# A change to a kernel

A Trainium2 kernel in raw Bass. Each change is traced through the code before it is run; then its result is given, and at the end why.

## The inputs

From the reference program:

~~~python
D_MODEL = 1024
BATCH = 1
SEQ = 512
DEPTH = 2
RET_HEADS = 4
RET_DK = 128
RET_DV = 256
RET_CHUNK = 128
SWA_Q_HEADS = 16
SWA_KV_HEADS = 2
SWA_HEAD_DIM = 64
WINDOW = 128
SWA_BLOCK = 128
D_FF = 2816
ROPE_THETA = 10000.0
NORM_EPS = 1e-6
MAX_POS_OFFSET = 1024
N_MOD = 9
RET_QK_WIDTH = RET_HEADS * RET_DK
RET_V_WIDTH = RET_HEADS * RET_DV
SWA_Q_WIDTH = SWA_Q_HEADS * SWA_HEAD_DIM
SWA_KV_WIDTH = SWA_KV_HEADS * SWA_HEAD_DIM
IN_SPLITS = (RET_QK_WIDTH, RET_QK_WIDTH, RET_V_WIDTH, RET_V_WIDTH, SWA_Q_WIDTH, SWA_KV_WIDTH, SWA_KV_WIDTH, D_MODEL, D_MODEL)
IN_COLS = sum(IN_SPLITS)
kernel_name = 'hybrid_retention_swa_macaron_adaln'
_drawn_inputs = setup_inputs
def setup_inputs(seed: int = 0) -> dict:
    key = jax.random.key(seed)
    ks = jax.random.split(key, 20)
    f32 = jnp.float32
    def dense(k, shape, fan_in, mult=1.0):
        return jax.random.normal(k, shape, f32) * (mult * fan_in ** -0.5)
    def gains(k, shape):
        return 1.0 + 0.05 * jax.random.normal(k, shape, f32)
    x = jax.random.normal(ks[0], (BATCH, SEQ, D_MODEL), f32)
    c = jax.random.normal(ks[1], (BATCH, D_MODEL), f32)
    offset = jax.random.randint(ks[2], (BATCH, 1), 0, MAX_POS_OFFSET, dtype=jnp.int32)
    positions = (offset + jnp.arange(SEQ, dtype=jnp.int32)[None, :]).astype(jnp.int32)
    return {
        'x': x,
        'c': c,
        'positions': positions,
        'norm_ffn1': gains(ks[3], (DEPTH, D_MODEL)),
        'norm_mix': gains(ks[4], (DEPTH, D_MODEL)),
        'norm_ffn2': gains(ks[5], (DEPTH, D_MODEL)),
        'final_norm': gains(ks[6], (D_MODEL,)),
        'w_ada': dense(ks[7], (DEPTH, D_MODEL, N_MOD * D_MODEL), D_MODEL, 0.5),
        'b_ada': 0.02 * jax.random.normal(ks[8], (DEPTH, N_MOD * D_MODEL), f32),
        'ffn1_w_up': dense(ks[9], (DEPTH, D_MODEL, 2 * D_FF), D_MODEL),
        'ffn1_w_down': dense(ks[10], (DEPTH, D_FF, D_MODEL), D_FF),
        'ffn2_w_up': dense(ks[11], (DEPTH, D_MODEL, 2 * D_FF), D_MODEL),
        'ffn2_w_down': dense(ks[12], (DEPTH, D_FF, D_MODEL), D_FF),
        'w_in': dense(ks[13], (DEPTH, D_MODEL, IN_COLS), D_MODEL),
        'sinks': jax.random.normal(ks[14], (DEPTH, SWA_Q_HEADS), f32),
        'w_branch_ret': dense(ks[15], (DEPTH, RET_V_WIDTH, D_MODEL), RET_V_WIDTH),
        'w_branch_swa': dense(ks[16], (DEPTH, SWA_Q_WIDTH, D_MODEL), SWA_Q_WIDTH),
        'w_out': dense(ks[17], (DEPTH, D_MODEL, D_MODEL), D_MODEL),
    }
def setup_inputs(seed=0):
    import zlib
    import numpy as np
    out = dict(_drawn_inputs(seed))
    spreads = {}
    factors = {'norm_ffn1': 5.276, 'norm_mix': 3.673, 'norm_ffn2': 5.129, 'sinks': 38.052}
    for name, (base, spread) in spreads.items():
        noise = np.random.default_rng([zlib.crc32(name.encode()), seed]).standard_normal(out[name].shape)
        drawn = base * np.exp(spread * noise) if base else spread * noise
        out[name] = jnp.asarray(drawn.astype(out[name].dtype))
    for name, factor in factors.items():
        out[name] = (out[name] * factor).astype(out[name].dtype)
    return out
~~~

## The kernel

This version passes the check below. Parts that the changes do not touch are left out, as marked.

~~~python
import numpy as np
import concourse.bass as bass
from concourse import mybir
from contextlib import ExitStack, contextmanager
D, T, DEPTH, P = 1024, 512, 2, 128
FF = 2816
KT = D // P
TT = T // P
FT = FF // P
HALF = FT // 2
RH, DV = 4, 256
QH, HD = 16, 64
EPS = 1e-6
MOD_TILES = 9 * KT
RQ, RK, RG, SQ, SK, SV, GR, GS = 0, 4, 16, 24, 32, 33, 34, 42
RV_COL = 1024
UP_UNIT, DOWN_UNIT = KT * P, HALF * P
HALF_PAIRS = HALF + KT // 2
FFN_PAIRS = 2 * HALF_PAIRS
V_PAIRS = 4
KV_PAIR = FFN_PAIRS
# ... lines 22 to 27 left out
LAYER_PAIRS = FFN2 + FFN_PAIRS
UNGATED = V_PAIRS
# ... lines 30 to 37 stand in the diff
LAYER_SIDES = 1 + 6 * RH
ADDED = KT - 2
H_IN_A = 2 * KT - HALF
LAYER_SHIFTS = 10
LAYER_USED = 2 + (KT - 1) + 2
LAG, SPREAD_AT = 3, 2
# ... lines 44 to 55 left out
K_ID, K_COL = 0, P
K_FOLD = K_COL + 8
K_DECAY = K_FOLD + P
K_MASK = K_DECAY + RH * T
# ... lines 60 to 64 left out
    for col, half in ((0, 64), (2, 32)):
# ... lines 66 to 77 left out
    for half in range(2):
# ... lines 79 to 83 left out
def decoder(nc, x, c, positions, norm_ffn1, norm_mix, norm_ffn2, final_norm, w_ada, b_ada,
            ffn1_w_up, ffn1_w_down, ffn2_w_up, ffn2_w_down, w_in, sinks, w_branch_ret,
            w_branch_swa, w_out, consts, out):
    F, R, I32 = mybir.dt.float32, mybir.dt.float32r, mybir.dt.int32
    ACT, ALU, AX = mybir.ActivationFunctionType, mybir.AluOpType, mybir.AxisListType
    ctx = ExitStack()
    with ctx:
        def sb(name, shape, dtype):
            return ctx.enter_context(nc.sbuf_tensor("sb_" + name, shape, dtype))
        def sem(name):
            return ctx.enter_context(nc.semaphore(name))
        XV = sb("x_or_values", [P, KT, T], F)
        Hhi, Hlo = sb("h_hi", [P, KT, T], R), sb("h_lo", [P, KT, T], R)
        Ahi, Alo = sb("a_hi", [P, 2 * KT, T], R), sb("a_lo", [P, 2 * KT, T], R)
# ... lines 98 to 100 left out
        K = sb("consts", [P, K_ALL], F)
# ... lines 102 to 106 left out
        mod = sb("mod", [P, MOD_TILES], F)
        gain = sb("gain", [P, KT], F)
        half_gate = sb("half_gate", [P, KT], F)
# ... lines 110 to 115 stand in the diff
        squares = view(0, 1024).rearrange("p (s t) -> p s t", s=2)
        square_sum = view(1024, T)
        merged_ret = view(0, 4096).rearrange("p (k t) -> p k t", t=T)
        ada_raw = [view(at, 1024).rearrange("p (k c) -> p k c", c=256) for at in (4096, 5120)]
        ada_acc = view(6144, 256)
# ... lines 121 to 127 stand in the diff
        side, work = view(6400, 512), view(6912, 512)
        tbuf = [view(7424 + 512 * s, 512) for s in range(3)]
        xtok = view(0, 4096).rearrange("p (t d) -> p t d", d=D)
        vec_rows = view(6400, 384).rearrange("p (a c) -> p a c", c=P)
        out_tok = view(0, 4096).rearrange("p (t d) -> p t d", d=D)
        first_raw = [view(at, D) for at in (4096, 5120, 8448)] + [K[:, K_DECAY + D * n:K_DECAY + D * (n + 1)] for n in range(3)] + [
            view(9472, D), view(10496, D), angle_tables[:, 0:D]]
        kept = [[view(D * (2 * p + s), D) if p + s < 2 else angle_tables[:, D:2 * D] for s in range(2)] for p in range(2)]
# ... lines 136 to 147 left out
        ident, ones = K[:, K_ID:K_ID + P], K[:, K_COL + 4:K_COL + 5]
# ... lines 149 to 156 left out
        pA = [ctx.enter_context(nc.psum_tensor(f"ps_proj{s}", [P, T], F)) for s in range(2)]
        pM = ctx.enter_context(nc.psum_tensor("ps_mid", [P, 4, T], F))
        pO = ctx.enter_context(nc.psum_tensor("ps_o", [P, T], F))
        pS = ctx.enter_context(nc.psum_tensor("ps_small", [P, T], F))
        last_banks = [pA[0], pA[1], pO, pS]
        pC, pU = pM[:, 3, :], pM[:, 2, 0:4]
        pair_banks = [pA, [pM[:, 0, :], pM[:, 1, :]], [pM[:, 2, :], pM[:, 3, :]]]
        first_sums = [pS[:, 16:18], pO[:, 0:2]]
        x_spill = nc.dram_tensor("x_spill", [P, KT * T], F, kind="Internal").ap()
        const_in, vec_in, tables_in = sem("const_in"), sem("vec_in"), sem("tables_in")
        x_in, kept_in = [sem(f"x_in{t}") for t in range(TT)], [[sem(f"kept_in{p}{s}") for s in range(2)] for p in range(2)]
# ... lines 168 to 170 left out
        bank_free = [sem("bank_free0"), sem("bank_free1")]
        first_in = [sem(f"first_in{n}") for n in range(2 * KT)]
        first_used, first_step, scale_sum, shift_sum_done, scale_col, scale_mod, first_col, first_mod = (
            sem(n) for n in ("first_used", "first_step", "scale_sum", "shift_sum_done", "scale_col", "scale_mod", "first_col", "first_mod"))
# ... lines 175 to 177 left out
        ada_fold, mod_done = sem("ada_fold"), sem("mod_done")
# ... lines 179 to 181 left out
        sq_ready, sq_used, ss_ready, rstd_ready, rb_ready = sem("sq_ready"), sem("sq_used"), sem("ss_ready"), sem("rstd_ready"), sem("rb_ready")
        gain_ready, gx_hi, gx_lo, h_used = sem("gain_ready"), sem("gx_hi"), sem("gx_lo"), sem("h_used")
        shift_read, shift_made, shift_ps, shift_cols, scaled = sem("shift_read"), sem("shift_made"), sem("shift_ps"), sem("shift_cols"), sem("scaled")
        row_ready = sem("row_ready")
        key_biased, sv_biased, sv_ps = sem("key_biased"), sem("sv_biased"), sem("sv_ps")
        t_ready, split_hi, split_lo = sem("t_ready"), sem("split_hi"), sem("split_lo")
        act_hi, act_lo = sem("act_hi"), sem("act_lo")
# ... lines 189 to 197 left out
        z_ready, y_first, y_last, o_first, o_last, stored = (sem(n) for n in ("z_ready", "y_first", "y_last", "o_first", "o_last", "stored"))
        carrier = {"sp": sem("sp_carrier"), "pool": sem("pool_carrier"), "dve": sem("dve_carrier")}
# ... lines 200 to 210 left out
            def mark(self, ins):
                ins.then_inc(self.sem, 1)
                self.n += 1
                self.made += 1
            def wait(self):
                self.eng.wait_ge(self.sem, self.base + self.n)
            @contextmanager
            def loop(self, first, end, each):
                start, made = self.base + self.n, self.made
                with self.eng.Fori(first, end) as i:
                    self.base, self.n = start + (i - first) * each, 0
                    yield i
                    assert self.made - made == each, self.made - made
                self.made = made + (end - first) * each
                self.base, self.n = start + (end - first) * each, 0
        def pair_no(l, off):
            return l * LAYER_PAIRS + off
        def gated_no(l, off):
            return l * LAYER_GATED + (off if off < V0 else off - UNGATED)
        def job_no(l, q):
            return l * JOBS + q - FIRST_JOBS
        def fold_no(l, n):
            return FOLDS * l + n
        GATE_FOLD, MIX_FOLD, REST_FOLD, NEXT_FOLD = 0, 1, 2, 3
# ... lines 235 to 238 left out
        FFN = (("ffn1", 0), ("ffn2", FFN2))
# ... lines 240 to 276 left out
        def _(sp):
# ... lines 278 to 282 left out
                    sp.sem_inc(carrier["sp"], 1)
                    sp.wait_ge(shift_read, shifts + s + 1)
                if carried:
                    sp.sem_inc(carrier["sp"], 1)
# ... lines 287 to 290 left out
                def up(i, b, carried=False, shifts=None):
                    for s in range(2):
                        load(b, s, up_v[f][l, s, HALF * half + i], carried=carried, shifts=shifts)
# ... lines 294 to 306 left out
            def first_block(n):
                at = D if n < KT else 0
# ... lines 309 to 312 left out
            for n in range(2 * KT):
# ... lines 314 to 320 left out
                if n == KT + TT - 1:
                    for s in range(2):
# ... lines 323 to 333 stand in the diff
            with sp.Fori(0, DEPTH) as l:
                with sp.If(l > 0):
# ... lines 336 to 361 left out
                for first, end in ((0, 4), (4, KT)):
# ... lines 363 to 365 left out
                    if first == 0:
                        sp.wait_ge(split_lo, LAYER_SPLITS * l + NORM_SPLIT["ffn2"])
                        sp.wait_ge(x_out, 16 * (l + 1))
                        sp.dma_start(XV[:, :, :].rearrange("p k t -> p (k t)"), x_spill).then_inc(x_back, 16)
                with sp.Fori(0, KT // 2) as j:
                    for s in range(2):
                        load(pair_no(l, OUT0) + j, s, sq_v["out"][l, 2 * j + s])
# ... lines 373 to 382 stand in the diff
            pool.wait_ge(const_in, 16 * 2)
            pool.wait_ge(vec_in, 16 * (5 + DEPTH))
            pool.tensor_copy(pos_f[:, :], pos_i[:, :]).then_inc(pos_done, 1)
            pool.wait_ge(pos_done, 1)
            pool.wait_ge(unit_done, 2 * HALF + 3)
            angle_tmp = pos_i[:, :].bitcast(F)
            angles(pool, st, 0, cos_r[:, :], sin_r[:, :], angle_tmp).then_inc(ang_done_r, 1)
            pool.wait_ge(ang_done_r, 1)
            angles(pool, st, 2, cos_s[:, :], sin_s[:, :], angle_tmp).then_inc(ang_done_s, 1)
            def add_squares(no, k):
                pool.wait_ge(sq_ready, KT * no + k + 1)
# ... lines 394 to 397 left out
            def shift_products(l, name, b, p, ready, value, between=lambda: None):
# ... lines 399 to 403 left out
                for s in range(2):
# ... lines 405 to 411 left out
                    shift = mod[:, MOD_COL[name]:MOD_COL[name] + KT].unsqueeze(2).broadcast_to([P, KT, P])
                    pool.tensor_tensor(shift_tmp.rearrange("p (k c) -> p k c", c=P), raw[s][:, 0:UP_UNIT].rearrange("p (k c) -> p k c", c=P),
                                       shift, ALU.mult).then_inc(shift_read, 1)
                    pool.wait_ge(shift_read, no + 1)
                    pool.sem_inc(carrier["pool"], 1)
                    for n in (UP_UNIT // 2, UP_UNIT // 4):
                        st.mark(pool.tensor_tensor(shift_tmp[:, 0:n], shift_tmp[:, 0:n], shift_tmp[:, n:2 * n], ALU.add))
# ... lines 419 to 424 stand in the diff
                shift_products(l, "mix", pair_no(l, KV_PAIR), 0, mod_done, fold_no(l, MIX_FOLD) + 2,
                               lambda: add_squares(3 * l + 1, ADDED))
                pool.wait_ge(ss_ready, 3 * l + 2)
                pool.sem_inc(carrier["pool"], 1)
# ... lines 429 to 468 left out
        def _(act):
# ... lines 470 to 496 left out
            def load_job(l, q):
                for s in range(2):
                    act.wait_ge(ada_used, 2 * job_no(l, q) + s + 1)
                    act.dma_start(ada_raw[s], ada_v[l, q, s]).then_inc(ada_in[s], 16)
            def load_next_layers_job(l, n):
                with act.If(l < DEPTH - 1):
                    next_l = nc.s_assert_within(l + 1, 1, DEPTH - 1, skip_runtime_bounds_check_because="the last layer does not come here")
                    for s in range(2):
                        act.wait_ge(ada_used, 2 * job_no(l, JOBS + n) + s + 1)
                        act.dma_start(ada_raw[s], ada_v[next_l, n, s]).then_inc(ada_in[s], 16)
# ... lines 507 to 527 left out
                def gate(p):
                    act.wait_ge(scaled, 4 * l + 2 * f + p + 1)
                    act.wait_ge(bank_free[1], g0 + p + 1)
                    act.activation(side, work, ACT.Silu, bias=shift_col[:, 2 * p:2 * p + 1]).then_inc(bank_free[0], 1)
                def rest(p):
                    act.wait_ge(bank_free[1], g0 + p + 2)
                    act.activation(Ahi[:, p, :], work, ACT.Copy).then_inc(act_hi, 1)
# ... lines 535 to 555 left out
            def ffn(l, f):
                name, first = FFN[f]
                for half in range(2):
# ... lines 559 to 561 left out
                    def up(i, n_next, load=None, split_first=True):
# ... lines 563 to 572 left out
                        act.activation(Ahi[:, i, :], work, ACT.Copy).then_inc(act_hi, 1)
                    if half == 0:
                        if f:
                            first_pairs(l, f, lambda: None)
# ... lines 577 to 593 stand in the diff
                        end = half == 1 and isinstance(j, int) and j > 0
                        for s in range(2):
# ... lines 596 to 599 left out
                            if half == 1:
                                square(3 * l + (3 if f else 1), 2 * j + s, s, bank_free[s], g0 + HALF + j + 2)
                                in_next_layer(act, l, f, lambda: scaled_hi(3 * l + (3 if f else 1), 2 * j + s))
                                if f:
# ... lines 604 to 610 stand in the diff
                    down(KT // 2 - 1, UP_UNIT, None if half else next_job)
# ... lines 612 to 654 left out
            def first_layers_pairs():
# ... lines 656 to 667 stand in the diff
                act.wait_ge(rb_ready, 1)
# ... lines 669 to 690 stand in the diff
                b = pair_no(l, KV_PAIR)
# ... lines 692 to 748 left out
                    def gate(s):
                        act.wait_ge(unit_done, 2 * (b + 2) + s + 3)
                        act.wait_ge(rope_done, rope0 + 4 + 1)
                        if s:
                            act.wait_ge(bank_free[0], g + 2 + 2)
                        act.activation(side, pA[s][:, :], ACT.Tanh, scale=0.5).then_inc(swapped, 1)
# ... lines 755 to 814 left out
        def _(dve):
            st = Steps(dve, dve_step)
            dve.sem_inc(lo_ready, 2)
            for s in range(2):
                dve.sem_inc(bank_free[s], 1)
            for own in (rope_done, mod_done, o_done, act_lo, mg_lo):
# ... lines 821 to 827 stand in the diff
                dve.tensor_tensor(Wlo[s][:, 0:n], raw[s][:, 0:n], Whi[s][:, 0:n].bitcast(F), ALU.subtract).then_inc(lo_ready, 1)
            def ada_sum_job(l, q, slot):
                no = job_no(l, q)
                for k in range(KT):
# ... lines 832 to 836 left out
                    else:
                        ins = dve.scalar_tensor_tensor(ada_acc, ada_raw[s][:, k % 4, :], col, ada_acc, ALU.mult, ALU.add)
# ... lines 839 to 849 left out
            def ada_store(fold, q, n, bias):
                dve.wait_ge(ada_fold, fold + 1)
                for a in range(4):
                    rows = slice(32 * a, 32 * (a + 1))
                    last = dve.tensor_tensor(mod[rows, 2 * q:2 * (q + n)], pC[rows, 0:8 * n].rearrange("p (x a) -> p x a", a=4)[:, :, a],
                                             vcols[rows, bass.ds(64 + bias, 2 * n)], ALU.add)
                last.then_inc(mod_done, 1)
# ... lines 857 to 901 left out
                def gate(p):
                    dve.wait_ge(unit_done, 2 * (b0 + p) + 3)
                    dve.wait_ge(act_lo, a0 + p + 1)
                    dve.tensor_tensor(work, pair_banks[p][0][:, :], rstd_row, ALU.mult).then_inc(scaled, 1)
                def value(p):
                    dve.wait_ge(unit_done, 2 * (b0 + p) + 4)
                    dve.wait_ge(bank_free[0], g0 + p + 2)
                    dve.wait_ge(shift_cols, shift_no(l, name) // 2 + p + 1)
                    st.mark(dve.tensor_tensor(work, pair_banks[p][1][:, :], rstd_row, ALU.mult))
                    st.wait()
                    dve.scalar_tensor_tensor(work, work, shift_col[:, 2 * p + 1:2 * p + 2], side, ALU.add, ALU.mult).then_inc(bank_free[1], 1)
                def rest(p):
                    dve.wait_ge(act_hi, a0 + p + 1)
                    dve.tensor_tensor(Alo[:, p, :], work, Ahi[:, p, :].bitcast(F), ALU.subtract).then_inc(act_lo, 1)
# ... lines 916 to 961 left out
            def ffn(l, f):
                name, first = FFN[f]
                for half in range(2):
# ... lines 965 to 980 left out
                    def own_job(n):
                        n = HALF_JOBS * half + n
                        ada_sum_job(l, FIRST_JOBS + n, n)
                    def next_layers_job(n):
                        with dve.If(l < DEPTH - 1):
                            ada_sum_job(l, JOBS + n, n)
                    if half == 0:
                        if f:
                            first_pairs(l, f)
                        else:
                            with dve.If(l > 0):
# ... lines 992 to 1019 stand in the diff
                    def down(j, n_next):
                        first, end = half == 1 and isinstance(j, int) and j == 0, half == 1 and isinstance(j, int) and j > 0
                        no = 3 * l + (3 if f else 1)
                        for s in range(2):
# ... lines 1024 to 1028 left out
                            if first and s == 0:
# ... lines 1030 to 1033 left out
                                else:
                                    with dve.If(l < DEPTH - 1):
                                        dve.wait_ge(mod_done, fold_no(l, NEXT_FOLD) + 2)
                                        gain_of(next_layer(l), "ffn1", no)
# ... lines 1038 to 1052 stand in the diff
                first = dve.tensor_tensor(work, ps[:, :], cos[:, :], ALU.mult)
                if s is None:
                    st.mark(first)
                else:
                    first.then_inc(bank_free[s], 1)
# ... lines 1058 to 1093 left out
            def first_sum(n, acc, tile, done):
# ... lines 1095 to 1098 left out
                else:
                    dve.wait_ge(first_step, n)
                    ins = dve.scalar_tensor_tensor(acc, tile, col, acc, ALU.mult, ALU.add)
# ... lines 1102 to 1105 left out
            def first_columns(rows, n, at, bank, done, col):
                dve.wait_ge(first_used, done)
                diag = first_diag[:, 0:n * P].rearrange("p (m c) -> p m c", c=P)
                st.mark(dve.tensor_tensor(diag, rows.rearrange("p (m c) -> p m c", c=P), ident.unsqueeze(1).broadcast_to([P, n, P]), ALU.mult))
                st.wait()
                st.mark(dve.reduce_sum(first_red[:, 0:n], diag, AX.X))
                st.wait()
                dve.tensor_tensor(mod[:, at:at + n], first_red[:, 0:n], vcols[:, 64 + at:64 + at + n], ALU.add)
                dve.wait_ge(col, 1)
                return dve.tensor_tensor(mod[:, at + n:at + KT], bank[:, 0:KT - n], vcols[:, 64 + at + n:64 + at + KT], ALU.add)
# ... lines 1116 to 1129 left out
                if k == TT - 1:
                    split_weights(0, 1, UP_UNIT)
# ... lines 1132 to 1139 stand in the diff
            for k in range(3, KT):
                shift_block(k)
            def first_layers_pairs():
                def tile(k):
# ... lines 1144 to 1164 stand in the diff
                tile(1)
                split_weights(2, 0, UP_UNIT)
                dve.wait_ge(first_col, 1)
                dve.tensor_tensor(mod[:, 0:KT], pS[:, 0:KT], vcols[:, 64:64 + KT], ALU.add).then_inc(first_mod, 1)
                dve.wait_ge(first_mod, 1)
# ... lines 1170 to 1179 left out
                lo(4)
                tile(7)
# ... lines 1182 to 1203 stand in the diff
            st.wait()
            dve.sem_inc(dve_step, FIRST_PAIR_STEPS)
            with st.loop(0, DEPTH, LAYER_STEPS) as l:
# ... lines 1207 to 1209 left out
                    norm_tile(l, "mix", k)
# ... lines 1211 to 1217 left out
                dve.wait_ge(rb_ready, 4 * l + NORM_NO["mix"] + 1)
                tile(0)
                copy_shifts(l, "mix", 0)
                tile(1)
# ... lines 1222 to 1229 stand in the diff
                tile(3)
                lo(2)
# ... lines 1232 to 1390 left out
        def _(pe):
# ... lines 1392 to 1412 left out
            for k in range(TT, KT):
                if k == KT - 2:
                    pe.wait_ge(vec_in, 16 * (5 + DEPTH))
                    pe.transpose(pS[:, 0:64], vec_rows[0:64, 0, :], ident[0:64, 0:64])
                    for n in range(DEPTH):
                        last = pe.transpose(pS[:, 64 + MOD_TILES * n:64 + MOD_TILES * (n + 1)], vec_rows[0:MOD_TILES, 1 + n, :],
# ... lines 1419 to 1426 stand in the diff
                        pe.wait_ge(sq_ready, KT * no + KT)
# ... lines 1428 to 1434 stand in the diff
                pe.matmul(bank, Whi[s][:, w], lo, start=False, stop=False)
                return pe.matmul(bank, Wlo[s][:, w], hi, start=False, stop=last)
            def h_tile(k):
# ... lines 1438 to 1443 left out
            def unit(b, g, s, tiles, at=0, n=KT, waits={}, used=(), after={}, bank=None, freed=None):
                start_unit(b, g if freed is None else freed, s)
                bank = pA[s][:, :] if bank is None else bank
                for k in range(n):
                    if k in waits:
                        pe.wait_ge(*waits[k])
                    last = product(bank, s, k, *tiles(at + k), k == 0, k == n - 1)
                    if k in used:
                        last.then_inc(h_used, 1)
                    if k in after:
                        after[k]()
                last.then_inc(unit_done, 1)
            def shift_sums(l, name, p):
                pe.wait_ge(shift_made, shift_no(l, name) + 2 * p + 2)
# ... lines 1458 to 1473 stand in the diff
                pe.matmul(pC[:, 0:8 * n], fold_rows, ada_part[:, 8 * slot:8 * (slot + n)], start=True, stop=True).then_inc(ada_fold, 1)
            def spread_rstd(no, bank, at):
# ... lines 1476 to 1480 left out
            def first_columns(bank, n, acc):
                for m in range(n):
                    last = pe.matmul(bank[:, m:m + 1], acc[:, P * m:P * (m + 1)], ones, start=True, stop=True)
                return last
# ... lines 1485 to 1495 stand in the diff
                pe.wait_ge(scale_sum, 1)
                first_columns(pS[:, 240:240 + KT - SCALE_PE], KT - SCALE_PE, scale_acc).then_inc(scale_col, 1)
                idle(pair_banks[1][0], 3)
# ... lines 1499 to 1515 stand in the diff
                        pe.wait_ge(split_lo, k + 1)
                        last = product(pair_banks[2][0], 0, k, *tile(k), k == 0, k == KT - 1)
                        if k == KT - 1:
                            last.then_inc(unit_done, 1)
                    if k == LAG:
# ... lines 1521 to 1533 stand in the diff
                for half in range(2):
                    b0, g0 = pair_no(l, first + half * HALF_PAIRS), gated_no(l, first + half * HALF_PAIRS)
                    a0 = FT * (2 * l + f) + HALF * half
                    q0 = FIRST_JOBS + HALF_JOBS * half
# ... lines 1538 to 1560 left out
                    def down(j, between=lambda: None):
                        for s in range(2):
                            unit(b0 + HALF + j, g0 + HALF + j, s, a_tile, 0, HALF,
                                 {0: (act_lo, a0 + HALF), HALF - 1: (act_lo, a0 + HALF + 1)})
                            if s == 0:
# ... lines 1566 to 1577 stand in the diff
                            down(j)
# ... lines 1579 to 1598 left out
            def swa_values(no, half):
                for n in range(2):
                    blk = 2 * half + n
                    for kt in range(0 if blk else 1, 2):
                        for a in range(2):
                            at = T * a + 256 * n + P * kt
                            last = pe.matmul(pO[HD * a:HD * (a + 1), P * blk:P * (blk + 1)], sv_cur[:, blk - 1 + kt, :],
                                             probs_t[:, at:at + P], start=(kt == (0 if blk else 1)), stop=(kt == 1))
# ... lines 1607 to 1615 stand in the diff
                    if j == 4:
# ... lines 1617 to 1620 left out
                    pe.wait_ge(lo_ready, 2 * b + s + 3)
# ... lines 1622 to 1629 stand in the diff
                                pe.wait_ge(split_lo, LAYER_SPLITS * l + NORM_SPLIT["mix"] + k + 1)
# ... lines 1631 to 1744 left out
                ffn(l, 1)
# ... lines 1746 to 1758 stand in the diff
                if n == TT - 1:
                    pe.wait_ge(rstd_ready, 4 * DEPTH + 1)
# ... lines 1761 to 1778 left out
~~~

## The check

Each version is built for the chip and then run in the instruction-level simulator with its race detector on. The run must end, and the outputs must be finite and agree with the reference within bounds. A version can fail by a data race, a semaphore race, a deadlock, NaN or inf, wrong values, a read of memory that it has not written, or a refusal by the build. The simulator fills memory that was never written with NaN and refuses most reads of bytes that still belong to an earlier tile. The race detector takes semaphore waits and drains, with what follows from them, as order. Queue order serves between TensorE's matmuls and transposes, except in the row-tile case below; on another engine it does not order a compute instruction's write after an earlier compute instruction's read, whatever the distance. It also counts as data races, when nothing orders them, two engines on one PSUM bank and 32-partition quadrant, reads included; two matmuls from different row tiles of one tiling mode into one bank and quadrant; and two Pool instructions in which different Q7 cores both read or both write the same 16 partitions, the cores being counted from each operand's start partition. A wait on an engine's compute instruction covers its earlier compute instructions. Most reads of SBUF or PSUM bytes last written under another tensor's name are refused, padding included.

## Change 1, to the kernel above

~~~diff
--- before.py
+++ after.py
@@ -30,8 +30,8 @@
 LAYER_GATED = LAYER_PAIRS - UNGATED
 JOBS, FIRST_JOBS = 36, 8
 SCALE_PE, FIRST_BUFS = 4, 9
-HALF_JOBS = (JOBS - FIRST_JOBS) // 2
-GATE_JOBS, MIX_JOBS = HALF - 2, HALF + 4
+HALF_JOBS = HALF + KT // 2 - 2
+GATE_JOBS, MIX_JOBS = HALF - 3, HALF + 5
 FOLDS = 4
 LAYER_SPLITS = 4 * KT
 LAYER_ROPES = 1 + 4 * RH
@@ -110,6 +110,7 @@
         sink = sb("sinks", [P, DEPTH * QH], F)
         sm = sb("small", [P, 128], F)
         scratch = sb("scratch", [P, 12544], F)
+        ada_part = sb("ada_part", [P, 8 * (JOBS - FIRST_JOBS)], F)
         ret_last = sb("ret_last", [P, 2 * P], F)
         def view(at, n):
             return scratch[:, at:at + n]
@@ -121,7 +122,6 @@
         scale_acc, shift_sum = view(6912, (KT - SCALE_PE) * P), view(11520, D)
         first_diag, first_red = view(6400, SCALE_PE * P), view(7936, KT)
         ada_turned = view(8960, 256)
-        ada_part = view(9216, 8 * 28)
         shift_tmp = view(9472, 1024)
         shift_acc = [view(10496 + P * n, P) for n in range(4)]
         rstd_row = view(3584, 512)
@@ -323,11 +323,13 @@
                         load(1, s, up_v[0][0, s, 1])
             sp.wait_ge(xt_ps, 2 * TT)
             sp.wait_ge(ssq_done, TT)
-            for p in range(2):
+            def keep(p):
                 for s in range(2):
                     sp.dma_start(kept[p][s].rearrange("p (k c) -> p k c", c=P), up_v[0][0, s, p]).then_inc(kept_in[p][s], 16)
+            keep(0)
             for s in range(2):
                 load(2, s, up_v[0][0, s, 2])
+            keep(1)
             sp.wait_ge(first_step, 2 * KT - 1)
             sp.wait_ge(first_used, KT)
             tables()
@@ -373,10 +375,10 @@
                 ffn_loads(l, 1, 0)
                 ffn_loads(l, 1, 1)
             for n in range(TT):
-                sp.wait_ge(o_first, n + 1)
-                sp.wait_ge(o_last, n + 1)
-                sp.dma_start(out[0].rearrange("(t p) d -> p t d", p=P)[:, n, :], out_tok[:, n, :]).then_inc(stored, 16)
-            sp.wait_ge(stored, 16 * TT)
+                for done, at in ((o_first, 0), (o_last, T)):
+                    sp.wait_ge(done, n + 1)
+                    sp.dma_start(out[0, P * n:P * (n + 1), at:at + T], out_tok[:, n, at:at + T]).then_inc(stored, 16)
+            sp.wait_ge(stored, 16 * 2 * TT)
         @block.gpsimd
         def _(pool):
             st = Steps(pool, pool_step)
@@ -419,6 +421,22 @@
                         st.wait()
                         pool.sem_inc(carrier["pool"], 1)
                     pool.tensor_tensor(acc, shift_tmp[:, 0:P], shift_tmp[:, P:2 * P], ALU.add).then_inc(shift_made, 1)
+            pool.wait_ge(split_lo, KT)
+            pool.sem_inc(carrier["pool"], 1)
+            for s in range(2):
+                pool.wait_ge(kept_in[1][s], 16)
+                pool.sem_inc(carrier["pool"], 1)
+                shift = mod[:, 0:KT].unsqueeze(2).broadcast_to([P, KT, P])
+                st.mark(pool.tensor_tensor(shift_tmp.rearrange("p (k c) -> p k c", c=P), kept[1][s].rearrange("p (k c) -> p k c", c=P), shift, ALU.mult))
+                st.wait()
+                pool.sem_inc(carrier["pool"], 1)
+                for n in (UP_UNIT // 2, UP_UNIT // 4):
+                    st.mark(pool.tensor_tensor(shift_tmp[:, 0:n], shift_tmp[:, 0:n], shift_tmp[:, n:2 * n], ALU.add))
+                    st.wait()
+                    pool.sem_inc(carrier["pool"], 1)
+                pool.tensor_tensor(shift_acc[2 + s], shift_tmp[:, 0:P], shift_tmp[:, P:2 * P], ALU.add).then_inc(shift_made, 1)
+                pool.wait_ge(shift_made, 3 + s)
+                pool.sem_inc(carrier["pool"], 1)
             with st.loop(0, DEPTH, LAYER_SHIFTS * 2) as l:
                 for k in range(1, ADDED):
                     add_squares(3 * l + 1, k)
@@ -577,17 +595,16 @@
                         else:
                             with act.If(l > 0):
                                 first_pairs(l, f, lambda: None)
-                                up(2, UP_UNIT, lambda l, i: load_job(l, q0 + 1), False)
-                        job = (lambda l, i: load_next_layers_job(l, i - 2)) if f else (lambda l, i: load_job(l, q0 + i - 1))
+                                up(2, UP_UNIT, lambda l, i: load_job(l, q0), False)
+                        job = (lambda l, i: load_next_layers_job(l, i - 3)) if f else (lambda l, i: load_job(l, q0 + i - 2))
                         if f:
-                            up(2, UP_UNIT, job, False)
+                            up(2, UP_UNIT, lambda l, i: load_job(l, JOBS - 1), False)
                         with act.Fori(3, HALF - 1) as i:
                             up(i, UP_UNIT, job)
-                        up(HALF - 1, DOWN_UNIT, None if f else (lambda l, i: load_job(l, q0 + i - 1)))
+                        up(HALF - 1, DOWN_UNIT, job)
                     else:
                         own = None if f else (lambda l, i: load_job(l, q0 + i))
-                        up(0, UP_UNIT, (lambda l, i: load_next_layers_job(l, FIRST_JOBS)) if f else own)
-                        with act.Fori(1, HALF - 1) as i:
+                        with act.Fori(0, HALF - 1) as i:
                             up(i, UP_UNIT, own)
                         up(HALF - 1, DOWN_UNIT, own)
                     def down(j, n_next, load=None):
@@ -604,7 +621,7 @@
                                     in_last_layer(act, l, lambda: final_scale(2 * j + s))
                             if load and s == 0:
                                 load(l, j)
-                    next_job = (lambda l, j: load_job(l, q0 + HALF - 1 + half + j)) if f == 0 else None
+                    next_job = (lambda l, j: load_job(l, q0 + HALF - 2 + 2 * half + j)) if f == 0 else None
                     down(0, DOWN_UNIT, next_job)
                     with act.Fori(1, KT // 2 - 1) as j:
                         down(j, DOWN_UNIT, next_job)
@@ -656,12 +673,12 @@
                 def hi(*ks):
                     for k in ks:
                         norm_hi(0, "ffn1", k, 1)
-                def gate(p):
+                def gate(p, turn):
                     act.wait_ge(scaled, p + 1)
-                    act.wait_ge(bank_free[1], p + 1)
+                    act.wait_ge(bank_free[1], turn + 1)
                     act.activation(side, work, ACT.Silu, bias=shift_col[:, 2 * p:2 * p + 1]).then_inc(bank_free[0], 1)
-                def rest(p):
-                    act.wait_ge(bank_free[1], p + 2)
+                def rest(p, turn):
+                    act.wait_ge(bank_free[1], turn + 2)
                     act.activation(Ahi[:, p, :], work, ACT.Copy).then_inc(act_hi, 1)
                 split_weights(1, 0, UP_UNIT)
                 split_weights(1, 1, UP_UNIT)
@@ -669,22 +686,20 @@
                 act.activation(rstd_row, pO[:, :], ACT.Copy).then_inc(row_ready, 1)
                 split_weights(2, 0, UP_UNIT)
                 act.wait_ge(first_mod, 1)
+                load_job(0, FIRST_JOBS)
                 hi(0, 1)
                 split_weights(2, 1, UP_UNIT)
                 hi(2, 3, 4, 5, 6, 7)
-                load_job(0, FIRST_JOBS)
-                gate(0)
+                gate(0, 0)
                 split_weights(3, 0, UP_UNIT)
-                rest(0)
+                rest(0, 0)
                 split_weights(3, 1, UP_UNIT)
-                gate(1)
-                rest(1)
                 act.wait_ge(unit_done, 2 * 2 + 3)
-                act.wait_ge(bank_free[1], 3)
+                act.wait_ge(bank_free[1], 2)
                 act.activation(side, pair_banks[2][0], ACT.Silu).then_inc(bank_free[0], 1)
-                act.wait_ge(bank_free[1], 4)
-                act.activation(Ahi[:, 2, :], work, ACT.Copy).then_inc(act_hi, 1)
-                load_job(0, FIRST_JOBS + 1)
+                rest(2, 1)
+                gate(1, 2)
+                rest(1, 2)
             first_layers_pairs()
             with act.Fori(0, DEPTH) as l:
                 ffn(l, 0)
@@ -821,7 +836,7 @@
                 dve.sem_inc(own, 1)
             dve.sem_inc(ada_used, 2)
             dve.sem_inc(y_free, 2)
-            for own, n in ((sq_ready, KT), (sq_used, ADDED), (ss_ready, 1), (shift_read, 4), (shift_made, 4)):
+            for own, n in ((sq_ready, KT), (sq_used, ADDED), (ss_ready, 1), (shift_read, 4), (shift_made, 2)):
                 dve.sem_inc(own, n)
             def split_weights(b, s, n):
                 dve.wait_ge(hi_ready, 2 * b + s + 1)
@@ -992,28 +1007,22 @@
                                 made = st.made
                                 first_pairs(l, f)
                                 assert st.made - made == FIRST_PAIR_STEPS
-                                up(2, UP_UNIT, lambda n: own_job(1), False)
-                        job = (lambda n: next_layers_job(n - 2)) if f else (lambda n: own_job(n - 1))
+                                up(2, UP_UNIT, lambda n: own_job(0), False)
+                        job = (lambda n: next_layers_job(n - 3)) if f else (lambda n: own_job(n - 2))
                         if f:
-                            up(2, UP_UNIT, job, False)
+                            up(2, UP_UNIT, lambda n: ada_sum_job(l, JOBS - 1, JOBS - 1 - FIRST_JOBS), False)
                         with st.loop(3, HALF - 1, 0) as i:
                             up(i, UP_UNIT, job)
-                        up(HALF - 1, DOWN_UNIT, None if f else (lambda n: own_job(n - 1)))
+                        up(HALF - 1, DOWN_UNIT, job)
+                        if f:
+                            last = FIRST_JOBS + GATE_JOBS + MIX_JOBS
+                            ada_store(fold_no(l, REST_FOLD), last, JOBS - last, MOD_TILES * l + 2 * last)
                         if f == 0:
                             ada_store(fold_no(l, GATE_FOLD), FIRST_JOBS, GATE_JOBS, MOD_TILES * l + 2 * FIRST_JOBS)
-                        else:
-                            with dve.If(l < DEPTH - 1):
-                                ada_store(fold_no(l, NEXT_FOLD), 0, FIRST_JOBS, nc.s_assert_within(
-                                    MOD_TILES * (l + 1), MOD_TILES, MOD_TILES * (DEPTH - 1),
-                                    skip_runtime_bounds_check_because="the last layer does not come here"))
                         halve_gate(l, name)
                     else:
                         own = None if f else own_job
-                        def early_job(n):
-                            with dve.If(l < DEPTH - 1):
-                                ada_sum_job(l, JOBS + FIRST_JOBS, 0)
-                        up(0, UP_UNIT, early_job if f else own)
-                        with st.loop(1, HALF - 1, 0) as i:
+                        with st.loop(0, HALF - 1, 0) as i:
                             up(i, UP_UNIT, own)
                         up(HALF - 1, DOWN_UNIT, own)
                     mixed = FIRST_JOBS + GATE_JOBS
@@ -1038,15 +1047,21 @@
                             if half == 1:
                                 in_next_layer(dve, l, f, lambda: scaled_lo(no, 2 * j + s))
                     down(0, DOWN_UNIT)
+                    first_own = HALF - 2 + 2 * half
                     if f == 0:
-                        own_job(HALF - 1 + half)
+                        own_job(first_own)
                     with st.loop(1, KT // 2 - 1, 0) as j:
                         down(j, DOWN_UNIT)
                         if f == 0:
-                            own_job(HALF - 1 + half + j)
+                            own_job(first_own + j)
                     down(KT // 2 - 1, UP_UNIT)
                     if f == 0 and half == 0:
-                        own_job(HALF + KT // 2 - 2)
+                        own_job(first_own + KT // 2 - 1)
+                    if f and half == 0:
+                        with dve.If(l < DEPTH - 1):
+                            ada_store(fold_no(l, NEXT_FOLD), 0, FIRST_JOBS, nc.s_assert_within(
+                                MOD_TILES * (l + 1), MOD_TILES, MOD_TILES * (DEPTH - 1),
+                                skip_runtime_bounds_check_because="the last layer does not come here"))
             def rope(no, side_no, ps, cos, sin, outs, s=None):
                 dve.wait_ge(swapped, side_no + 1)
                 dve.wait_ge(rope_done, no + 1)
@@ -1132,8 +1147,8 @@
             def shift_block(k):
                 first_sum(KT + k, shift_sum, first_raw[(KT + k) % FIRST_BUFS], shift_sum_done)
             shift_block(0)
+            shift_block(1)
             split_weights(1, 0, UP_UNIT)
-            shift_block(1)
             rstd_of(TT, 1.0 / D, ssq_done, TT, sums=ssq)
             shift_block(2)
             split_weights(1, 1, UP_UNIT)
@@ -1144,21 +1159,21 @@
                     norm_tile(0, "ffn1", k, 0)
                 def lo(k):
                     norm_lo(0, "ffn1", k)
-                def gate(p):
+                def gate(p, turn):
                     dve.wait_ge(shift_ps, p + 1)
                     dve.tensor_copy(shift_col[:, 2 * p:2 * p + 2], first_sums[p]).then_inc(shift_cols, 1)
                     dve.wait_ge(unit_done, 2 * p + 3)
-                    dve.wait_ge(act_lo, p + 1)
+                    dve.wait_ge(act_lo, turn + 1)
                     dve.tensor_tensor(work, pair_banks[p][0][:, :], rstd_row, ALU.mult).then_inc(scaled, 1)
-                def value(p):
+                def value(p, turn):
                     dve.wait_ge(unit_done, 2 * p + 4)
-                    dve.wait_ge(bank_free[0], p + 2)
+                    dve.wait_ge(bank_free[0], turn + 2)
                     dve.wait_ge(shift_cols, p + 1)
                     st.mark(dve.tensor_tensor(work, pair_banks[p][1][:, :], rstd_row, ALU.mult))
                     st.wait()
                     dve.scalar_tensor_tensor(work, work, shift_col[:, 2 * p + 1:2 * p + 2], side, ALU.add, ALU.mult).then_inc(bank_free[1], 1)
-                def rest(p):
-                    dve.wait_ge(act_hi, p + 1)
+                def rest(p, turn):
+                    dve.wait_ge(act_hi, turn + 1)
                     dve.tensor_tensor(Alo[:, p, :], work, Ahi[:, p, :].bitcast(F), ALU.subtract).then_inc(act_lo, 1)
                 dve.wait_ge(row_ready, 1)
                 tile(0)
@@ -1182,22 +1197,20 @@
                 lo(5)
                 lo(6)
                 lo(7)
-                gate(0)
+                gate(0, 0)
                 split_weights(3, 0, UP_UNIT)
-                value(0)
-                rest(0)
+                value(0, 0)
+                rest(0, 0)
                 split_weights(3, 1, UP_UNIT)
-                gate(1)
-                value(1)
-                rest(1)
                 dve.wait_ge(unit_done, 2 * 2 + 4)
-                dve.wait_ge(bank_free[0], 4)
-                dve.wait_ge(act_lo, 3)
+                dve.wait_ge(bank_free[0], 3)
+                dve.wait_ge(act_lo, 2)
                 dve.tensor_tensor(work, side, pair_banks[2][1], ALU.mult).then_inc(bank_free[1], 1)
-                dve.wait_ge(act_hi, 3)
-                dve.tensor_tensor(Alo[:, 2, :], work, Ahi[:, 2, :].bitcast(F), ALU.subtract).then_inc(act_lo, 1)
-                for n in range(2):
-                    ada_sum_job(0, FIRST_JOBS + n, n)
+                rest(2, 1)
+                gate(1, 2)
+                value(1, 2)
+                rest(1, 2)
+                ada_sum_job(0, FIRST_JOBS, 0)
             first_layers_pairs()
             dve.wait_ge(tables_in, 32)
             st.mark(dve.tensor_scalar(sink[:, :], sink[:, :], -1.0, None, ALU.mult))
@@ -1222,8 +1235,6 @@
                 lo(0)
                 dve.wait_ge(row_ready, stage_no(l, "mix") + 1)
                 scaled_unit(0, rq)
-                rest = FIRST_JOBS + GATE_JOBS + MIX_JOBS
-                ada_store(fold_no(l, REST_FOLD), rest, JOBS - rest, MOD_TILES * l + 2 * rest)
                 tile(2)
                 lo(1)
                 scaled_unit(1, rk)
@@ -1419,8 +1430,9 @@
                                             ident[0:MOD_TILES, 0:MOD_TILES])
                     last.then_inc(cols_ps, 1)
                 first_rows(k, scale_rows)
-            def sum_squares(no):
-                for part, tile in enumerate((square_sum, squares[:, 1, :])):
+            def sum_squares(no, parts=(0, 1)):
+                for part in parts:
+                    tile = squares[:, 1, :] if part else square_sum
                     if part == 0:
                         pe.wait_ge(sq_used, ADDED * (no + 1))
                     else:
@@ -1428,7 +1440,8 @@
                     for t in range(TT):
                         last = pe.matmul(pS[:, t:t + 1], tile[:, P * t:P * (t + 1)], ones,
                                          start=(part == t == 0), stop=(part == 1), skip_group_check=True)
-                last.then_inc(ss_ready, 1)
+                if part:
+                    last.then_inc(ss_ready, 1)
             def product(bank, s, k, hi, lo, first, last):
                 w = slice(P * k, P * (k + 1))
                 pe.matmul(bank, Whi[s][:, w], hi, start=first, stop=False)
@@ -1458,16 +1471,15 @@
                 for n in (2 * p, 2 * p + 1):
                     last = pe.matmul(pU[:, n:n + 1], shift_acc[n], ones, start=True, stop=True)
                 last.then_inc(shift_ps, 1)
-            def first_pair(l, name, b, g, used=(), between=None):
+            def first_pair(l, name, b, g, used=(), sums_first=False):
                 no = stage_no(l, name)
                 def spread():
                     spread_rstd(4 * l + NORM_NO[name], pO, 0).then_inc(rb_ready, 1)
                 unit(b, g, 0, h_tile, waits={k: (gx_lo, KT * no + k + 1) for k in range(KT)}, after={2: lambda: sum_squares(no)})
-                if between:
+                if sums_first:
                     shift_sums(l, name, 0)
-                    between()
                 unit(b, g, 1, h_tile, used=used, after={SPREAD_AT: spread})
-                if not between:
+                if not sums_first:
                     shift_sums(l, name, 0)
             def fold_jobs(fold, end, slot, n):
                 pe.wait_ge(ada_part_done, end)
@@ -1485,11 +1497,18 @@
             def idle(bank, n):
                 for _ in range(n):
                     pe.matmul(bank, ident, XV[:, 0, :], start=True, stop=True)
-            def kept_columns(p, s):
-                pe.wait_ge(kept_in[p][s], 16)
-                for k in range(KT):
-                    last = pe.matmul(first_sums[p][:, s:s + 1], kept[p][s][:, P * k:P * (k + 1)], mod[:, k:k + 1], start=(k == 0), stop=(k == KT - 1))
+            def kept_columns(s, first, end):
+                if first == 0:
+                    pe.wait_ge(kept_in[0][s], 16)
+                for k in range(first, end):
+                    last = pe.matmul(first_sums[0][:, s:s + 1], kept[0][s][:, P * k:P * (k + 1)], mod[:, k:k + 1], start=(k == 0), stop=(k == KT - 1))
                 return last
+            def kept_sums():
+                pe.wait_ge(row_ready, 1)
+                pe.wait_ge(shift_made, 4)
+                for s in range(2):
+                    last = pe.matmul(first_sums[1][:, s:s + 1], shift_acc[2 + s], ones, start=True, stop=True)
+                last.then_inc(shift_ps, 1)
             def first_layers_pairs():
                 pe.wait_ge(xt_act, 2 * TT)
                 idle(pair_banks[1][0], 1)
@@ -1499,17 +1518,13 @@
                 for s in range(2):
                     unit(0, 0, s, h_tile, waits={} if s else {k: (gx_lo, k + 1) for k in range(KT)})
                 unit(1, 1, 0, h_tile, bank=pair_banks[1][0], freed=0, after={SPREAD_AT: lambda: spread_rstd(0, pO, 0).then_inc(rb_ready, 1)})
-                unit(1, 1, 1, h_tile, bank=pair_banks[1][1], freed=0, used=range(H_IN_A, KT - 1))
-                pe.wait_ge(shift_sum_done, 1)
-                first_columns(pS[:, 0:KT], KT, shift_sum).then_inc(first_col, 1)
-                idle(pair_banks[2][0], 1)
-                pe.wait_ge(first_mod, 1)
-                for s in range(2):
-                    last = kept_columns(0, s)
-                last.then_inc(shift_ps, 1)
+                def shift_columns():
+                    pe.wait_ge(shift_sum_done, 1)
+                    first_columns(pS[:, 0:KT], KT, shift_sum).then_inc(first_col, 1)
+                unit(1, 1, 1, h_tile, bank=pair_banks[1][1], freed=0, used=range(H_IN_A, KT - 1), after={KT - 2: shift_columns})
+                idle(pair_banks[2][0], 2)
                 def tile(k):
                     return normalised("ffn1", k)
-                pe.wait_ge(row_ready, 1)
                 start_unit(2, 0, 0)
                 for k in range(KT + LAG):
                     if k < KT:
@@ -1521,13 +1536,13 @@
                         start_unit(2, 0, 1)
                     if k >= LAG:
                         last = product(pair_banks[2][1], 1, k - LAG, *tile(k - LAG), k == LAG, k == KT + LAG - 1)
-                    if k in (1, LAG + 1):
-                        sums = kept_columns(1, int(k > LAG))
-                        if k > LAG:
+                    if 1 <= k <= 4:
+                        sums = kept_columns((k - 1) // 2, 4 * ((k - 1) % 2), 4 * ((k - 1) % 2) + 4)
+                        if k == 4:
                             sums.then_inc(shift_ps, 1)
                 last.then_inc(unit_done, 1)
-                for s in range(2):
-                    unit(3, 3, s, tile, freed=1)
+                unit(3, 3, 0, tile, freed=1)
+                unit(3, 3, 1, tile, freed=1, after={2: kept_sums})
             first_layers_pairs()
             def ffn(l, f):
                 name, first = FFN[f]
@@ -1566,12 +1581,17 @@
                                 between()
                     def fold_next():
                         with pe.If(l < DEPTH - 1):
+                            pe.wait_ge(mod_done, fold_no(l, REST_FOLD) + 2)
                             fold_jobs(fold_no(l, NEXT_FOLD), job_no(l, JOBS + FIRST_JOBS), 0, FIRST_JOBS)
                     mixed, rest = GATE_JOBS, GATE_JOBS + MIX_JOBS
                     if half == 0:
-                        down(0, fold_next if f else (lambda: fold_jobs(fold_no(l, GATE_FOLD), job_no(l, FIRST_JOBS + mixed), 0, mixed)))
+                        if f:
+                            fold_jobs(fold_no(l, REST_FOLD), job_no(l, JOBS), rest, JOBS - FIRST_JOBS - rest)
+                        down(0, (lambda: None) if f else (lambda: fold_jobs(fold_no(l, GATE_FOLD), job_no(l, FIRST_JOBS + mixed), 0, mixed)))
                         with pe.Fori(1, KT // 2) as j:
                             down(j)
+                        if f:
+                            fold_next()
                     elif f == 0:
                         down(0, lambda: fold_jobs(fold_no(l, MIX_FOLD), job_no(l, FIRST_JOBS + rest), mixed, MIX_JOBS))
                         with pe.Fori(1, KT // 2) as j:
@@ -1607,9 +1627,7 @@
                 return last
             with pe.Fori(0, DEPTH) as l:
                 ffn(l, 0)
-                rest = GATE_JOBS + MIX_JOBS
-                first_pair(l, "mix", pair_no(l, KV_PAIR), gated_no(l, KV_PAIR), range(KT - 1),
-                           lambda: fold_jobs(fold_no(l, REST_FOLD), job_no(l, JOBS), rest, JOBS - FIRST_JOBS - rest))
+                first_pair(l, "mix", pair_no(l, KV_PAIR), gated_no(l, KV_PAIR), range(KT - 1), True)
                 pe.wait_ge(shift_cols, shift_no(l, "mix") // 2 + 1)
                 for j in range(2 * V_PAIRS):
                     b, s = pair_no(l, V0 + j // 2), j % 2
@@ -1622,8 +1640,6 @@
                     for t in range(TT):
                         if j == 4:
                             pe.wait_ge(v_done, 2 * TT * l + t + 1)
-                        if j == 0 and t == TT - 1:
-                            pe.wait_ge(mod_done, fold_no(l, REST_FOLD) + 2)
                         for kk in range(2):
                             k = 2 * (j % 4) + kk
                             if j < 4 and t == 0:
@@ -1746,13 +1762,15 @@
             def turn(bank, n, k, first):
                 return pe.transpose(bank[:, P * (k - first):P * (k - first + 1)], XV[:, k, P * n:P * (n + 1)], ident)
             half = KT // 2
+            sum_squares(3 * DEPTH, (0,))
             for k in range(half):
+                if k == half // 2:
+                    sum_squares(3 * DEPTH, (1,))
                 pe.wait_ge(z_ready, k + 1)
                 for n in range(TT):
                     last = turn(pM[:, n, :], n, k, 0)
                     if k == half - 1:
                         last.then_inc(y_first, 1)
-            sum_squares(3 * DEPTH)
             for s in range(2):
                 pe.wait_ge(bank_free[s], LAYER_GATED * DEPTH + 1)
             for n in range(TT):
~~~

### Trace

1. Hunks in order.
- Constants: HALF_JOBS 14 → 13, GATE_JOBS 9 → 8, MIX_JOBS 15 → 16; rest = 24 in both, 4 rest jobs (32..35).
- `ada_part` leaves `scratch` and becomes an SBUF tensor [128, 224] fp32, 896 bytes per partition.
- SP: `keep(1)` moves after `load(2, ...)`; the output store splits into 8 DMAs, `stored` waits 128.
- Pool: new block reads `kept[1][s]` and `mod[:, 0:KT]`, writes `shift_tmp` and `shift_acc[2+s]`, increments `shift_made`.
- ACT and DVE ffn: job numbering shifts; job 35 moves into ffn2 pair 2; REST and NEXT stores move.
- ACT and DVE first pairs: order becomes 0, 2, 1 with `turn` counts; `load_job(0, 8)` is earlier; job 9 is removed there.
- DVE preset of `shift_made` 4 → 2.
- PE: `sum_squares` parts; `kept_sums` into `pO[:, 0:2]`; `shift_columns` inside unit (1,1,1); `first_mod` wait removed, `row_ready` wait moved; `kept_columns` interleaved; folds move.

2. Job order, ACT against DVE. In ffn1 half 0, q0 = 8. Layer 0 loads job 8 in the first pairs and layer 1 loads it at `up(2)`. Pairs i = 3..10 give q0+i-2 = 9..16. Down jobs: q0+9+j = 17..20 for j = 0..3. Half 1 has q0 = 21: up jobs 21..31, down jobs 21+11+j = 32..34 for j = 0..2. DVE: `own_job(n-2)` gives n = 1..8 (jobs 9..16), `first_own` = 9 gives 9..12 (jobs 17..20); half 1 gives 13..23, then `first_own` = 11 gives 24..26 (jobs 32..34). Job 35 runs at ffn2 `up(2)` into slot 27, columns 216..224, the last of 224. Next-layer jobs i-3 = 0..7 use slots 0..7. `job_no` runs 0..26, 27, 28..35, then job_no(1, 8) = 36. The sequence is gapless on both engines.

3. Does a fold wait for a job that needs a later PE unit? GATE waits job_no(l,16) = 8 jobs, q = 8..15; job 15 sits at pair 9, before PE `down(0)`. MIX waits 24 jobs, through q = 31 at half 1 pair 10. REST waits 28 jobs, through job 35 at pair 2. NEXT waits 36, through pair 10, and is issued after the half 0 down loop. All are reachable. The DVE stores come in order GATE, MIX, REST, NEXT, matching fold numbers 0..3. In the last layer REST is fold 6, after layer 0's four and two more: `ada_fold` reaches 7, as `fold + 1` asks.

4. Bank of `pC` and `pU`. The REST fold now writes `pC` in ffn2 half 0 after the up units. `pair_banks[2]` shares that bank but only the first layer's pairs print a use of it. The previous reader of that bank is DVE's multiply in `swa_gate`, which precedes DVE increments that PE waits on later. The NEXT fold waits `mod_done` ≥ REST+2, which with the preset 1 is the REST store's increment. The removed wait in the value loop guarded `pM` against the old REST store, which has gone from there. After the NEXT store, DVE continues into half 1 increments that PE's down units wait on through `act_lo`.

5. Are the REST columns needed earlier? They are `mod` columns 64..71, the ffn2 gate, and `halve_gate(l, name)` follows the store as it does for GATE; its wait lines are left out. Slots 0..7 are rewritten at ffn2, long after the GATE fold read them. Job 8 of layer 1 rewrites slot 0 after the NEXT store, which waited on that fold's `ada_fold`. `gain_of` still waits `mod_done` ≥ NEXT+2.

6. PE lost `pe.wait_ge(first_mod, 1)`. Is the read of `mod[:, k]` in `kept_columns` ordered? The first call comes at k = 1, after `pe.wait_ge(split_lo, 2)`. On DVE the `first_mod` add and its wait precede the later `lo` calls, and ACT waits `first_mod` before `hi(0, 1)`. A DVE `split_lo` increment therefore covers it. The same wait orders PE's writes to `pS[:, 16:18]` after DVE's read of `pS[:, 0:KT]`. Column 16's group (k = 1, 2) ends before column 17's `start=True` at k = 3; per the Trainium skill, "PSUM — Partial Sum Buffer", that flag clears bits, not data, so column 16 survives.

7. `shift_columns` runs inside unit (1,1,1) and waits `shift_sum_done`. DVE reaches `shift_block(7)` after `split_weights(1, 1)`, before its `row_ready` wait, and needs nothing from a later PE unit in the printed lines. It writes `pS`, a bank apart from the open group in `pM[:, 1]`.

8. Turn counts, presets 1. `bank_free[0]`: gate 0 → 2, pair 2 Silu → 3, gate 1 → 4. `bank_free[1]`: value 0 → 2, pair 2 → 3, value 1 → 4. `act_hi`: 1, 2, 3; `act_lo`: 2, 3, 4. ACT's pair 2 Silu overwrites `side` after `bank_free[1]` ≥ 2. DVE's pair 2 multiply waits 3 and `act_lo` ≥ 2. `gate(1, 2)` on DVE waits `act_lo` ≥ 3; on ACT `scaled` ≥ 2 and `bank_free[1]` ≥ 3. `value(1, 2)` waits 4. Totals equal the old ones.

9. Cycle through `kept_sums`? For its bank, unit (3, s) with `freed=1` needs only pair 0's release, which needs `shift_ps` ≥ 1, given at k = 4. `kept_sums` waits `shift_made` ≥ 4; Pool's block waits `split_lo` ≥ 8 and `kept_in[1]`. DVE `gate(1)` waits `shift_ps` ≥ 2 and feeds nothing that unit 3 needs before `kept_sums`. Later units into `pA` follow the left-out `start_unit`. Pool first waits `unit_done` ≥ 2·11+3 = 25 at its top, before the angle tables, and the new block is printed after those lines. PE issues `kept_sums` inside unit (3,3,1), at k = 2.

10. Value of `unit_done` there. The wait form `2p + 3` for pair p, s = 0 and `2p + 4` for s = 1 means a preset of 2. Pairs 0, 1, 2 give 8, unit (3,3,0) gives 9. PE then stops at `pe.wait_ge(shift_made, 4)` with `unit_done` = 9. `shift_made` stands at DVE's new preset of 2, and the only printed increments are Pool's. Pool is held at `pool.wait_ge(unit_done, 2 * HALF + 3)`, needing 25, the first unit of pair 11. That line is printed as kernel text at line 387, outside the diff, and the diff's Pool hunk adds lines only after `shift_products`. Only PE's printed lines raise `unit_done` in this span. Each engine waits on the other, on any schedule.

11. One doubt: the printed text might be a version in which that wait is harmless. The hunk at 373–382 ends at `st = Steps(pool, pool_step)` and does not touch it, so Pool's order is const waits, `pos_f` copy, `unit_done` ≥ 25, angles, new block. The cycle stands.

12. Could a race come before the hang? Pool's new accesses never start. `keep(1)` writes `view(2048, D)` and `angle_tables[:, D:2D]` after the same `xt_ps` and `ssq_done` waits. The earlier `load_job(0, 8)` writes `ada_raw`, bytes shared with `first_raw[0:2]`, after ACT's `first_mod` wait, which follows DVE's last shift block; PE's `first_rows` reads precede `first_col`. The idle matmuls into `pM[:, 2]` keep their place. The tail changes are never reached; their counts (8 × 16 = 128) agree. The added 896 bytes cannot be summed against the limit, since sizes are left out.

13. Weighing. The job and turn counts close. The PE–Pool cycle of steps 9 to 11 is certain: PE needs `shift_made` 4 at `unit_done` 9, Pool needs `unit_done` 25 before raising `shift_made`. A space refusal is possible only on unseen totals, and no earlier race shows in the printed lines. The forecast is a deadlock.

Verdict before the run: it deadlocks (chance of passing: 4 in 100).

### Result

The version deadlocked.

~~~text
DeadlockException: Deadlock detected!
simulate(): machine quiescent with 53 timeline(s) still parked — deadlock:
  core 0 I-1015: parked on SemWait { wait: SyncWait { sync_type: semaphore, id: 115, ant_name: Some("unit_done"), wait_mode: sem_ge_imm, wait_value: Some(25), wait_reg: None }, receive_overhead_ns: 35 }
  core 0 I-11276: parked on SemWait { wait: SyncWait { sync_type: semaphore, id: 114, ant_name: Some("lo_ready"), wait_mode: sem_ge_reg, wait_value: None, wait_reg: Some("SP_tmp_214") }, receive_overhead_ns: 0 }
  core 0 I-1698: parked on SemWait { wait: SyncWait { sync_type: semaphore, id: 174, ant_name: Some("scaled"), wait_mode: sem_ge_imm, wait_value: Some(2), wait_reg: None }, receive_overhead_ns: 4 }
[cut]
~~~

## Trying a fix

Steps 9 to 11 found this cycle: I-1015, `unit_done` ≥ 25, is Pool's `2 * HALF + 3`, while PE stops in `kept_sums` at `shift_made` ≥ 4 with `unit_done` 9. I-1698, `scaled` ≥ 2, is ACT's `gate(1, 2)` behind it. Pool must run the new block before that wait.

~~~diff
--- before.py
+++ after.py
@@ -387,9 +387,4 @@
             pool.tensor_copy(pos_f[:, :], pos_i[:, :]).then_inc(pos_done, 1)
             pool.wait_ge(pos_done, 1)
-            pool.wait_ge(unit_done, 2 * HALF + 3)
-            angle_tmp = pos_i[:, :].bitcast(F)
-            angles(pool, st, 0, cos_r[:, :], sin_r[:, :], angle_tmp).then_inc(ang_done_r, 1)
-            pool.wait_ge(ang_done_r, 1)
-            angles(pool, st, 2, cos_s[:, :], sin_s[:, :], angle_tmp).then_inc(ang_done_s, 1)
             def add_squares(no, k):
                 pool.wait_ge(sq_ready, KT * no + k + 1)
@@ -438,4 +433,9 @@
                 pool.wait_ge(shift_made, 3 + s)
                 pool.sem_inc(carrier["pool"], 1)
+            pool.wait_ge(unit_done, 2 * HALF + 3)
+            angle_tmp = pos_i[:, :].bitcast(F)
+            angles(pool, st, 0, cos_r[:, :], sin_r[:, :], angle_tmp).then_inc(ang_done_r, 1)
+            pool.wait_ge(ang_done_r, 1)
+            angles(pool, st, 2, cos_s[:, :], sin_s[:, :], angle_tmp).then_inc(ang_done_s, 1)
             with st.loop(0, DEPTH, LAYER_SHIFTS * 2) as l:
                 for k in range(1, ADDED):
~~~

Pool now needs only `split_lo` 8 and `kept_in[1]`, both reachable before `kept_sums`, so `shift_made` reaches 4 and PE goes on to `unit_done` 25. The angles, which likely write into `angle_tables`, now follow the reads of `kept[1][1]`, and the wait for `shift_made` 4 orders them. No count or space total changes. The remaining risk is a race or wrong value in the moved folds, the rest of the reordered pairs or the tail, which the hang kept from running. Chance of passing: 77 in 100.

The patched version passed the check.

The run confirms that the cycle was the fault and that no second one lay behind it; the patched version was not run on a chip. The patch cures it and adds no wait: `unit_done` reaches 25 only after `kept_sums`, which needs the block's last increment. "Pool now needs only" is false: the `const_in`, `vec_in` and `pos_done` waits still precede the block. The angles' write into `angle_tables` is a guess.

## Why change 1 failed

The deciding rule comes from the code: an engine does not pass a `wait_ge` until the count is met, so a block inherits every wait that precedes it on its engine's stream. Before the change the Pool wait was harmless, because DVE preset `shift_made` to 4 and PE summed pair 1 itself through `kept_columns`. A chip would hang too (not run): the Trainium skill, "Debugging Trainium Hangs", names an unsatisfiable set of semaphore waits as a usual cause of hangs.

The trace in hindsight. Steps 9 and 10 decided it, and they hold. Step 10 inferred the preset of 2 from the wait forms, the preset line being left out; the message confirms the value 25 but not the 9. Steps 5 and 9 rested partly on left-out lines: the waits of `halve_gate`, and `start_unit`. The run reached the simulator, which settles the space doubt of steps 12 and 13. The patched version differs from the failing one in the order of the Pool block and the angle lines alone, so the job, fold, turn and tail counts of steps 2 to 8 and 12 satisfy the check as a whole, though no run tested them singly.

To carry over. When a change makes an engine wait for increments from a new block on another engine, list every wait that precedes the new block on that engine's stream, unchanged lines included. None of them may need work that comes after a wait for the new increments, whether directly or through a third engine.
